# A change to a kernel

A Trainium2 kernel in Tile for eight cores. Each change is traced through the code before it is run; then its result is given, and at the end why.

## The inputs

From the reference program:

~~~python
D_MODEL = 1024
BATCH = 1
SEQ = 512
DEPTH = 2
N_EVEN = (DEPTH + 1) // 2
N_ODD = DEPTH // 2
D_FF = 2816
POOL_WINDOWS = (2, 4, 8, 16)
POOL_GROUPS = len(POOL_WINDOWS)
POOL_DIM = D_MODEL // 2
POOL_GROUP_DIM = POOL_DIM // POOL_GROUPS
MLA_HEADS = 8
QK_NOPE_DIM = D_MODEL // 16
QK_ROPE_DIM = D_MODEL // 32
QK_HEAD_DIM = QK_NOPE_DIM + QK_ROPE_DIM
V_HEAD_DIM = D_MODEL // 16
Q_LORA_RANK = 3 * D_MODEL // 8
KV_LORA_RANK = D_MODEL // 4
ROPE_THETA = 10000.0
Q_BLOCK = 128
MIX_IN_EVEN = POOL_DIM + Q_LORA_RANK + KV_LORA_RANK + QK_ROPE_DIM
MIX_OUT_EVEN = POOL_DIM + MLA_HEADS * V_HEAD_DIM
CONV_DIM = D_MODEL
CONV_WIDTH = 3
NORM_EPS = 1e-6
kernel_name = "hybrid_pool_mla_shortconv_macaron"
_drawn_inputs = setup_float32
def setup_float32(seed: int = 0) -> dict:
    key = jax.random.key(0)
    ks = iter(jax.random.split(key, 32))
    def dense(shape, fan_in):
        return jax.random.normal(next(ks), shape, jnp.float32) * (fan_in ** -0.5)
    def gain(shape):
        return 1.0 + 0.05 * jax.random.normal(next(ks), shape, jnp.float32)
    return {
        "x": jax.random.normal(next(ks), (BATCH, SEQ, D_MODEL), jnp.float32),
        "ffn1_norm": gain((DEPTH, D_MODEL)),
        "ffn1_w_gate": dense((DEPTH, D_MODEL, D_FF), D_MODEL),
        "ffn1_w_up": dense((DEPTH, D_MODEL, D_FF), D_MODEL),
        "ffn1_w_down": dense((DEPTH, D_FF, D_MODEL), D_FF),
        "mix_norm": gain((DEPTH, D_MODEL)),
        "ffn2_norm": gain((DEPTH, D_MODEL)),
        "ffn2_w_gate": dense((DEPTH, D_MODEL, D_FF), D_MODEL),
        "ffn2_w_up": dense((DEPTH, D_MODEL, D_FF), D_MODEL),
        "ffn2_w_down": dense((DEPTH, D_FF, D_MODEL), D_FF),
        "a_w_in": dense((N_EVEN, D_MODEL, MIX_IN_EVEN), D_MODEL),
        "a_q_a_norm": gain((N_EVEN, Q_LORA_RANK)),
        "a_w_q_up": dense((N_EVEN, Q_LORA_RANK, MLA_HEADS * QK_HEAD_DIM), Q_LORA_RANK),
        "a_kv_a_norm": gain((N_EVEN, KV_LORA_RANK)),
        "a_w_kv_up": dense((N_EVEN, KV_LORA_RANK, MLA_HEADS * (QK_NOPE_DIM + V_HEAD_DIM)), KV_LORA_RANK),
        "a_q_head_norm": gain((N_EVEN, QK_HEAD_DIM)),
        "a_k_head_norm": gain((N_EVEN, QK_HEAD_DIM)),
        "a_w_pool": dense((N_EVEN, POOL_GROUPS, POOL_GROUP_DIM, POOL_GROUP_DIM), POOL_GROUP_DIM),
        "a_pool_scale": gain((N_EVEN, POOL_DIM)),
        "a_w_out": dense((N_EVEN, MIX_OUT_EVEN, D_MODEL), MIX_OUT_EVEN),
        "c_w_in": dense((N_ODD, D_MODEL, 3 * CONV_DIM), D_MODEL),
        "c_conv_w": dense((N_ODD, CONV_WIDTH, CONV_DIM), CONV_WIDTH),
        "c_w_out": dense((N_ODD, CONV_DIM, D_MODEL), CONV_DIM),
    }
def setup_float32(seed=0):
    import zlib
    import numpy as np
    out = dict(_drawn_inputs(seed))
    spreads = {}
    factors = {'a_q_a_norm': 8.0,
     'a_kv_a_norm': 5.918,
     'a_q_head_norm': 8.0,
     'a_k_head_norm': 8.0,
     'ffn2_norm': 7.751,
     'a_pool_scale': 7.855}
    for name, (base, spread) in spreads.items():
        noise = np.random.default_rng([zlib.crc32(name.encode()), seed]).standard_normal(out[name].shape)
        drawn = base * np.exp(spread * noise) if base else spread * noise
        out[name] = __import__('jax').numpy.asarray(drawn.astype(out[name].dtype))
    for name, factor in factors.items():
        out[name] = (out[name] * factor).astype(out[name].dtype)
    return out
def setup_inputs():
    return {k: jnp.asarray(v).astype(jnp.bfloat16) for k, v in setup_float32(0).items()}
~~~

## The kernel

This version passes the check below.

~~~python
import numpy as np
import ml_dtypes
import concourse.bass as bass
import concourse.tile as tile
from concourse import mybir
from concourse.expressions_rust import smin
BF = mybir.dt.bfloat16
HF = mybir.dt.float16
F32 = mybir.dt.float32
I32 = mybir.dt.int32
ALU = mybir.AluOpType
ACTF = mybir.ActivationFunctionType
AX = mybir.AxisListType
G8 = [list(range(8))]
ALL = ("core_a", "core_b", "hbm")
D = 1024
S = 512
NB = 4
T = S // NB
TO = T // 8
NT = T // 128
FFS = 352
EPS = 1e-6
LEAD = 4.0
FP = 384
U = T / 256.0
def input_shard_spec():
    col = (None, None, ALL)
    return {
        "ffn1_w_gate": col, "ffn1_w_up": col, "ffn1_w_down": (None, ALL, None),
        "ffn2_w_gate": col, "ffn2_w_up": col, "ffn2_w_down": (None, ALL, None),
        "a_w_q_up": col, "a_w_kv_up": col,
        "a_w_pool": (None, ("core_a", "core_b"), None, "hbm"),
        "a_pool_scale": (None, ALL),
        "c_conv_w": col,
        "c_w_out": (None, ALL, None),
    }
def _tables():
    bf = ml_dtypes.bfloat16
    pos = np.arange(S, dtype=np.float32)
    inv = (10000.0 ** (-np.arange(0, 32, 2, dtype=np.float32) / 32)).astype(np.float32)
    ang = pos[:, None] * inv[None, :]
    cos, sin = np.cos(ang).T, np.sin(ang).T
    rot = np.zeros((128, S // 128, 2, 32), np.float32)
    for t in range(S // 128):
        c, sn = cos.T[t * 128:(t + 1) * 128], sin.T[t * 128:(t + 1) * 128]
        rot[:, t, 0, 0:16], rot[:, t, 0, 16:32] = c, c
        rot[:, t, 1, 0:16], rot[:, t, 1, 16:32] = -sn, sn
    ident = np.eye(128, dtype=np.float32)
    q = np.arange(128)
    mask = np.where(q[None, :] <= q[:, None], 0.0, -1e30).astype(np.float32)
    band = np.zeros((4, 128, 3, 128), np.float32)
    for g, w in enumerate((2, 4, 8, 16)):
        for to in range(128):
            for ti in range(max(0, to - w + 1), to + 1):
                band[g, ti, 0, to] += 1.0 / min(to + 1, w)
                band[g, ti, 1, to] += 1.0 / w
            band[g, to, 0, to] -= 1.0
            band[g, to, 1, to] -= 1.0
            for ti in range(to - w + 1, 0):
                band[g, 128 + ti, 2, to] += 1.0 / w
    sel = np.zeros((128, 2, 32), np.float32)
    for i in range(32):
        sel[96 + i, 0, i] = 1.0
        sel[96 + i, 1, (i + 16) % 32] = 1.0
    cc = np.zeros((128, 8), np.float32)
    cc[:, 0] = 1.0 / 384
    cc[:, 1] = 1.0 / 256
    cb = np.concatenate([ident, mask, sel.reshape(128, 64), cc,
                         np.full((128, 128), 1.0 / D, np.float32)], axis=1)
    return (rot.reshape(128, -1), cb.astype(bf), ident,
            band.reshape(4 * 128, 384).astype(bf))
def kernel(tc, ins, outs):
    nc = tc.nc
    out = outs[0]
    V, A, PE, P, SP = nc.vector, nc.scalar, nc.tensor, nc.gpsimd, nc.sync
    t_rot, t_cb, t_id, t_band = _tables()
    d_rot = nc.inline_tensor(t_rot, name="t_rot")
    d_cb = nc.inline_tensor(t_cb, name="t_cb")
    d_id = nc.inline_tensor(t_id, name="t_id")
    d_band = nc.inline_tensor(t_band, name="t_band")
    from contextlib import ExitStack
    with ExitStack() as es:
        const = es.enter_context(tc.sbuf_pool(name="const", bufs=1))
        wp = es.enter_context(tc.sbuf_pool(name="wp", bufs=4))
        act = es.enter_context(tc.sbuf_pool(name="act", bufs=4))
        ex = es.enter_context(tc.sbuf_pool(name="ex", bufs=4))
        ps = es.enter_context(tc.psum_pool(name="ps", bufs=2))
        warm = const.tile([128, 1], F32, name="warm")
        V.memset(warm[:], 0.0)
        A.activation(out=warm[:], in_=warm[:], func=ACTF.Tanh)
        xt = []
        cb = const.tile([128, t_cb.shape[1]], BF, name="cb")
        def load_x(i):
            t = act.tile([128, D], BF, name="xtok", bufs=4)
            SP.dma_start(out=t[:], in_=ins["x"][0, i * 128:(i + 1) * 128, :])
            xt.append(t)
        W = {}
        paced = []
        def load(dst, src, after=None):
            if after is not None:
                V.tensor_copy(out=dst[tuple([slice(0, 1)] * len(dst.shape))], in_=after)
            SP.dma_start(out=dst, in_=src)
        def load_ffn(idx, pieces=2):
            l, f = divmod(idx, 2)
            n = "ffn%d" % (f + 1)
            st = 8 // pieces
            jobs = []
            for nm in ("gate", "up"):
                w = wp.tile([128, 8, FP], BF, name="w_" + nm)
                P.memset(w[:, :, FFS:], 0.0)
                src = ins[n + "_w_" + nm][l].rearrange("(k p) f -> p k f", p=128)
                for i in range(pieces):
                    jobs.append((w[:, i * st:(i + 1) * st, 0:FFS], src[:, i * st:(i + 1) * st, :]))
                W[idx, nm] = w
            w = wp.tile([128, 3, D], BF, name="w_down")
            src = ins[n + "_w_down"][l]
            jobs.append((w[:, 0:2, :], src[0:256, :].rearrange("(k p) f -> p k f", p=128)))
            jobs.append((w[0:96, 2, :], src[256:352, :]))
            W[idx, "down"] = w
            return jobs
        A.dma_start(out=cb[:], in_=d_cb[:, :])
        zz = const.tile([128, 512], BF, name="zz")
        V.memset(zz[:], 0.0)
        wz = ps.tile([128, 512], F32, name="g")
        for i in range(10):
            PE.matmul(wz[:], lhsT=zz[:, 0:128], rhs=zz[:], start=True, stop=True)
        load_x(0)
        load_x(1)
        gains_raw = const.tile([48, 128], BF, name="gains_raw")
        for j, nm in enumerate(("ffn1_norm", "mix_norm", "ffn2_norm")):
            A.dma_start(out=gains_raw[j * 16:(j + 1) * 16, :],
                        in_=ins[nm][:, :].rearrange("l (k p) -> (l k) p", p=128))
        for j in load_ffn(0):
            load(*j)
        load_x(2)
        load_x(3)
        pid = SP.partition_id()
        xo = const.tile([NB * TO, D], BF, name="xo")
        for b in range(NB):
            SP.dma_start(out=xo[b * TO:(b + 1) * TO, :], in_=ins["x"][0, bass.ds(pid * TO + b * T, TO), :])
        ident = cb[:, 0:128]
        identh = const.tile([128, 128], HF, name="identh")
        P.tensor_copy(out=identh[:], in_=ident)
        maskb = cb[:, 128:256]
        sel = cb[:, 256:320]
        ccol = cb[:, 320:328]
        onesm = cb[:, 328:456]
        g_ps = ps.tile([128, 48], BF, name="m")
        PE.transpose(g_ps[:], gains_raw[:], ident[0:48, 0:48])
        gains = const.tile([128, 3, 2, 8], F32, name="gains")
        V.tensor_copy(out=gains[:].rearrange("p a b c -> p (a b c)"), in_=g_ps[:])
        def gain(which, l):
            return gains[:, which, l, :]
        win = ins["a_w_in"][0].rearrange("(k p) f -> p k f", p=128)
        w_lat = const.tile([128, 8, 128], BF, name="w_lat")
        w_u = const.tile([128, 8, 128], BF, name="w_u")
        lat_off = smin(512 + pid * 128, 1184 - 128)
        SP.dma_start(out=w_lat[:], in_=win[:, :, bass.ds(lat_off, 128)])
        SP.dma_start(out=w_u[:], in_=win[:, :, bass.ds((pid // 2) * 128, 128)])
        w_q = const.tile([128, 3, 128], HF, name="w_q")
        wqr = const.tile([128, 3, 96], BF, name="wqr")
        SP.dma_start(out=wqr[:], in_=ins["a_w_q_up"][0].rearrange("(k p) f -> p k f", p=128))
        w_kv = const.tile([128, 2, 128], HF, name="w_kv")
        wkr = const.tile([128, 2, 128], BF, name="wkr")
        SP.dma_start(out=wkr[:], in_=ins["a_w_kv_up"][0].rearrange("(k p) f -> p k f", p=128))
        gl = const.tile([128, 5], BF, name="gl")
        SP.dma_start(out=gl[:, 0:3], in_=ins["a_q_a_norm"][0].rearrange("(k p) -> p k", p=128), allow_slow_non_contiguous=True)
        SP.dma_start(out=gl[:, 3:5], in_=ins["a_kv_a_norm"][0].rearrange("(k p) -> p k", p=128), allow_slow_non_contiguous=True)
        gh = const.tile([128, 2, 96], BF, name="gh")
        for j, nm in enumerate(("a_q_head_norm", "a_k_head_norm")):
            SP.dma_start(out=gh[:, j, :], in_=ins[nm][0:1, :].partition_broadcast(128).rearrange("p o d -> p (o d)"))
        psc = const.tile([64, 1], BF, name="psc")
        SP.dma_start(out=psc[:], in_=ins["a_pool_scale"][0].rearrange("(p o) -> p o", o=1), allow_slow_non_contiguous=True)
        rot = const.tile([128, S // 128, 2, 32], F32, name="rot")
        SP.dma_start(out=rot[:].rearrange("p a b c -> p (a b c)"), in_=d_rot[:, :])
        band = const.tile([128, 3, 128], BF, name="band")
        SP.dma_start(out=band[:], in_=d_band[bass.ds((pid // 2) * 128, 128), :].rearrange("p (a b) -> p a b", a=3))
        w_pool = const.tile([128, 64], BF, name="w_pool")
        SP.dma_start(out=w_pool[:], in_=ins["a_w_pool"][0, 0])
        w_out = const.tile([128, D], BF, name="w_out")
        SP.dma_start(out=w_out[0:64, :], in_=ins["a_w_out"][0, bass.ds(pid * 64, 64), :])
        SP.dma_start(out=w_out[64:128, :], in_=ins["a_w_out"][0, bass.ds(pid * 64 + 512, 64), :])
        glf = const.tile([128, 5], F32, name="glf")
        gqk = const.tile([128, 64], F32, name="gqk")
        gr = const.tile([128, 2, 2, 32], F32, name="gr")
        rt = const.tile([128, 2, S // 128, 2, 32], F32, name="rt")
        pscf = const.tile([64, 1], F32, name="pscf")
        xres = []
        utok = const.tile([128, 4, 64], HF, name="utok")
        kT = const.tile([96, S], HF, name="kT")
        vtok = const.tile([128, 4, 64], BF, name="vtok")
        cu = const.tile([128, S + 2], F32, name="cu")
        def prep():
            P.memset(cu[:, 0:2], 0.0)
            P.tensor_copy(out=glf[:], in_=gl[:])
            for k in range(3):
                P.tensor_scalar(out=w_q[:, k, 0:96], in0=wqr[:, k, :], scalar1=glf[:, k:k + 1], scalar2=None, op0=ALU.mult)
            P.tensor_copy(out=w_q[:, :, 96:112], in_=w_q[:, :, 80:96])
            P.tensor_copy(out=w_q[:, :, 112:128], in_=w_q[:, :, 64:80])
            for k in range(2):
                P.tensor_scalar(out=w_kv[:, k, :], in0=wkr[:, k, :], scalar1=glf[:, 3 + k:4 + k], scalar2=None, op0=ALU.mult)
            P.tensor_copy(out=pscf[:], in_=psc[:])
            c = float(96 ** -0.5)
            P.tensor_tensor(out=gqk[:], in0=gh[:, 0, 0:64], in1=gh[:, 1, 0:64], op=ALU.mult)
            P.tensor_scalar(out=gqk[:], in0=gqk[:], scalar1=c, scalar2=None, op0=ALU.mult)
            P.tensor_copy(out=gr[:, :, 0, :], in_=gh[:, :, 64:96])
            P.tensor_copy(out=gr[:, :, 1, 0:16], in_=gh[:, :, 80:96])
            P.tensor_copy(out=gr[:, :, 1, 16:32], in_=gh[:, :, 64:80])
            P.tensor_scalar(out=gr[:, 0], in0=gr[:, 0], scalar1=c, scalar2=None, op0=ALU.mult)
            for j in range(2):
                for t in range(S // 128):
                    P.tensor_tensor(out=rt[:, j, t], in0=rot[:, t], in1=gr[:, j], op=ALU.mult)
        CW = {}
        def load_conv():
            cin = ins["c_w_in"][0].rearrange("(k p) (j f) -> p k j f", p=128, j=3)
            cw = const.tile([128, 8, 3, 128], BF, name="cw")
            co = const.tile([128, D], BF, name="co")
            cvb = const.tile([128, 3], BF, name="cvb")
            SP.dma_start(out=cvb[:], in_=ins["c_conv_w"][0].rearrange("j p -> p j"), allow_slow_non_contiguous=True)
            cv = const.tile([128, 3], F32, name="cv")
            P.tensor_copy(out=cv[:], in_=cvb[:])
            CW.update(cw=cw, co=co, cv=cv)
            return [(cw[:, :, j, :], cin[:, :, j, bass.ds(pid * 128, 128)]) for j in range(3)] + [(co[:], ins["c_w_out"][0])]
        def rsqrt(dst, src, shape, tag):
            y = act.tile(shape, F32, name="rq_y" + tag)
            a = act.tile(shape, F32, name="rq_a" + tag)
            ix = tuple([slice(None)] * len(shape))
            V.tensor_scalar(out=y[ix].bitcast(I32), in0=src.bitcast(I32), scalar1=-0.5, scalar2=float(0x5F111077),
                            op0=ALU.mult, op1=ALU.add)
            V.tensor_tensor(out=a[ix], in0=y[ix], in1=y[ix], op=ALU.mult)
            V.tensor_tensor(out=a[ix], in0=a[ix], in1=src, op=ALU.mult)
            V.scalar_tensor_tensor(out=a[ix], in0=a[ix], scalar=-2.2533052, in1=a[ix], op0=ALU.add, op1=ALU.mult)
            V.scalar_tensor_tensor(out=dst, in0=a[ix], scalar=2.28251879, in1=y[ix], op0=ALU.add, op1=ALU.mult)
        def a2a(b, y):
            r = ex.tile([128, 8, 8 * TO], HF, name="recv")
            with tc.collective(replica_groups=G8, shared_outs=[r[:]], sems=1, stream="s%d" % b) as cc:
                inc = cc.remote_dma_broadcast_einops(r[:], y[:].rearrange("p s c t -> p s (c t)"),
                                                     remote_sem=cc.sems[0], rearrange="R P S F -> S P R F")
                cc.wait_inc(cc.sems[0], inc, acquire=[r[:]])
            return r
        def ag(b, src, shape, name, bufs=4):
            r = ex.tile(shape, BF if name == "fin" else HF, name=name, bufs=bufs)
            with tc.collective(replica_groups=G8, shared_outs=[r[:]], sems=1, stream="s%d" % b) as cc:
                inc = cc.remote_dma_broadcast_einops(r[:], src, remote_sem=cc.sems[0], repeat="R P F -> S P R F")
                cc.wait_inc(cc.sems[0], inc, acquire=[r[:]])
            return r
        def project(b, ktiles):
            y = ex.tile([128, 8, 8, TO], HF, name="ysend")
            for cp in range(2):
                yp = ps.tile([128, 4, T], F32, name="y")
                for j in range(4):
                    c = 4 * cp + j
                    for i, (w, rhs) in enumerate(ktiles):
                        PE.matmul(yp[:, j, :], lhsT=w(c), rhs=rhs, start=i == 0, stop=i == len(ktiles) - 1)
                o = y[:, :, 4 * cp:4 * cp + 4, :].rearrange("p s c t -> p c s t")
                i_ = yp[:].rearrange("p c (s t) -> p c s t", t=TO)
                A.activation(out=o, in_=i_, func=ACTF.Copy)
                if cp == 0:
                    yield 4 * len(ktiles) * 0.134 * U, 0.0, False
            r = a2a(b, y)
            yield 4 * len(ktiles) * 0.134 * U, 3.5, True
            return r
        def reduce_norm(b, recv, scale, g, norm=True):
            sp = ps.tile([128, 8 * TO], F32, name="m")
            for s in range(8):
                PE.matmul(sp[:], lhsT=ident, rhs=recv[:, s, :], start=s == 0, stop=s == 7)
            x = xres[b]
            xf = x[:].rearrange("p c t -> p (c t)")
            V.scalar_tensor_tensor(out=xf, in0=sp[:], scalar=scale, in1=xf, op0=ALU.mult, op1=ALU.add)
            for _ in range(2):
                if paced:
                    load(*paced.pop(0), after=xf[0:1, 0:1])
            if not norm:
                yield 1.1 * U, 0.8, True
                return None
            sq = act.tile([128, 8, TO], BF, name="sq")
            A.activation(out=sq[:].rearrange("p c t -> p (c t)"), in_=xf, func=ACTF.Square)
            xg = act.tile([128, 8, TO], F32, name="xg")
            V.tensor_tensor(out=xg[:], in0=x[:], in1=g.unsqueeze(2).to_broadcast([128, 8, TO]), op=ALU.mult)
            yield 1.1 * U, 1.2, True
            mp = ps.tile([128, TO], F32, name="m")
            for c in range(8):
                PE.matmul(mp[:], lhsT=onesm, rhs=sq[:, c, :], start=c == 0, stop=c == 7)
            ms = act.tile([128, TO], F32, name="ms")
            V.tensor_scalar(out=ms[:], in0=mp[:], scalar1=EPS, scalar2=None, op0=ALU.add)
            rs = act.tile([128, TO], F32, name="rs")
            rsqrt(rs[:], ms[:], [128, TO], "n")
            hn = act.tile([128, 8, TO], HF, name="hn")
            V.tensor_tensor(out=hn[:], in0=xg[:], in1=rs[:].unsqueeze(1).to_broadcast([128, 8, TO]), op=ALU.mult)
            r = ag(b, hn[:].rearrange("p c t -> p (c t)"), [128, 8, 8 * TO], "hnall")
            yield 0.25, 4.5, False
            v = r[:].rearrange("p s (k t) -> p s k t", t=TO)
            return lambda k, lo=0, n=8: v[:, lo:lo + n, k, :]
        def ffn(b, idx, hn):
            h = act.tile([128, 3, T], BF, name="h")
            wg, wu, wd = W[idx, "gate"], W[idx, "up"], W[idx, "down"]
            gp = ps.tile([128, 3, T], F32, name="g")
            up = ps.tile([128, 3, T], F32, name="u")
            for w, p in ((wg, gp), (wu, up)):
                for t in range(3):
                    for k in range(8):
                        PE.matmul(p[:, t, :], lhsT=w[:, k, t * 128:(t + 1) * 128], rhs=hn(k), start=k == 0, stop=k == 7)
                    if t < 2 or p is gp:
                        yield 1.07 * U, 0.0, False
            th = act.tile([128, 3, T], F32, name="th", bufs=2)
            A.activation(out=th[:], in_=gp[:], func=ACTF.Tanh, scale=0.5)
            V.scalar_tensor_tensor(out=th[:], in0=th[:], scalar=1.0, in1=gp[:], op0=ALU.add, op1=ALU.mult)
            V.tensor_tensor(out=h[:], in0=th[:], in1=up[:], op=ALU.mult)
            yield 1.07 * U, 1.5, False
            kt = [(lambda c, t=t, M=M: wd[:M, t, c * 128:(c + 1) * 128], h[:M, t, :]) for t, M in enumerate((128, 128, 96))]
            return (yield from project(b, kt))
        def mixer_a(b, hn):
            lp = ps.tile([128, T], F32, name="g")
            for k in range(8):
                PE.matmul(lp[:], lhsT=w_lat[:, k, :], rhs=hn(k), start=k == 0, stop=k == 7)
            ls = act.tile([128, T], HF, name="ls")
            A.activation(out=ls[:], in_=lp[:], func=ACTF.Copy)
            L = ag(b, ls[:], [128, 8, T], "lat")
            yield 1.07 * U, 0.0, False
            up = ps.tile([128, T], F32, name="u")
            for k in range(8):
                PE.matmul(up[:], lhsT=w_u[:, k, :], rhs=hn(k), start=k == 0, stop=k == 7)
            ut = act.tile([128, T], HF, name="ut")
            V.tensor_copy(out=ut[:], in_=up[:])
            yield 1.07 * U, 0.6, False
            wp_ = ps.tile([128, NT, 64], F32, name="y")
            for tt in range(NT):
                PE.matmul(wp_[:, tt, :], lhsT=ut[:, tt * 128:(tt + 1) * 128], rhs=w_pool[:], start=True, stop=True)
            V.tensor_copy(out=utok[:, b * NT:(b + 1) * NT, :], in_=wp_[:])
            yield 0.1, 0.6, False
            po = ps.tile([64, T], F32, name="u")
            for tt in range(NT):
                gi = b * NT + tt
                o = po[:, tt * 128:(tt + 1) * 128]
                PE.matmul(o, lhsT=utok[:, gi, :], rhs=band[:, 0 if gi == 0 else 1, :], start=True, stop=gi == 0)
                if gi:
                    PE.matmul(o, lhsT=utok[:, gi - 1, :], rhs=band[:, 2, :], start=False, stop=True)
            cat = act.tile([128, T], BF, name="cat")
            V.tensor_scalar(out=cat[0:64, :], in0=po[:], scalar1=pscf[:], scalar2=None, op0=ALU.mult)
            yield 0.15, 2.0, False
            sqL = act.tile([128, 5, T], BF, name="sqL", bufs=2)
            A.activation(out=sqL[:], in_=L[:, 0:5, :], func=ACTF.Square)
            qT = act.tile([96, T], HF, name="qT")
            fq = []
            for tt in range(NT):
                ts = slice(tt * 128, (tt + 1) * 128)
                gi = b * NT + tt
                kp = ps.tile([128, 192], F32, name="y")
                for j in range(2):
                    PE.matmul(kp[:, 0:128], lhsT=L[:, 3 + j, ts], rhs=w_kv[:, j, :], start=j == 0, stop=j == 1)
                PE.matmul(kp[:, 128:192], lhsT=L[:, 5, ts], rhs=sel, start=True, stop=True)
                qp = ps.tile([128, 128], F32, name="u")
                for k in range(3):
                    PE.matmul(qp[:], lhsT=L[:, k, ts], rhs=w_q[:, k, :], start=k == 0, stop=k == 2)
                acc = act.tile([128, 3], F32, name="acc")
                jk = act.tile([128, 96], BF, name="jk")
                c = float(96 ** -0.5)
                A.activation(out=jk[:, 0:64], in_=kp[:, 0:64], func=ACTF.Square, scale=c, accum_out=acc[:, 0:1])
                A.activation(out=jk[:, 64:96], in_=kp[:, 128:160], func=ACTF.Square, scale=c, accum_out=acc[:, 1:2])
                jq = act.tile([128, 96], BF, name="jq")
                A.activation(out=jq[:], in_=qp[:, 0:96], func=ACTF.Square, scale=c, accum_out=acc[:, 2:3])
                qt = act.tile([128, 96], HF, name="qt")
                q2 = act.tile([128, 2, 32], F32, name="q2")
                V.tensor_tensor(out=q2[:], in0=qp[:, 64:128].rearrange("p (a c) -> p a c", a=2), in1=rt[:, 0, gi], op=ALU.mult)
                V.tensor_tensor(out=qt[:, 0:64], in0=qp[:, 0:64], in1=gqk[:], op=ALU.mult)
                V.tensor_tensor(out=qt[:, 64:96], in0=q2[:, 0, :], in1=q2[:, 1, :], op=ALU.add)
                yield 0.55, 0.8, True
                sp = ps.tile([128, 2], F32, name="m")
                for k in range(3):
                    PE.matmul(sp[:, 0:1], lhsT=sqL[:, k, ts], rhs=ccol[:, 0:1], start=k == 0, stop=k == 2)
                for j in range(2):
                    PE.matmul(sp[:, 1:2], lhsT=sqL[:, 3 + j, ts], rhs=ccol[:, 1:2], start=j == 0, stop=j == 1)
                X = act.tile([128, 3], F32, name="X")
                F = act.tile([128, 4], F32, name="F")
                e = act.tile([128, 2], F32, name="e")
                V.tensor_scalar(out=e[:], in0=sp[:], scalar1=EPS, scalar2=None, op0=ALU.add)
                V.scalar_tensor_tensor(out=X[:, 1:2], in0=acc[:, 1:2], scalar=EPS, in1=e[:, 1:2], op0=ALU.add, op1=ALU.mult)
                V.scalar_tensor_tensor(out=X[:, 0:1], in0=e[:, 0:1], scalar=EPS, in1=acc[:, 2:3], op0=ALU.mult, op1=ALU.add)
                V.tensor_tensor(out=X[:, 1:2], in0=X[:, 1:2], in1=acc[:, 0:1], op=ALU.add)
                V.tensor_copy(out=X[:, 2:3], in_=e[:, 1:2])
                rsqrt(F[:, 0:3], X[:], [128, 3], "c")
                V.scalar_tensor_tensor(out=F[:, 3:4], in0=F[:, 1:2], scalar=F[:, 2:3], in1=X[:, 2:3], op0=ALU.mult, op1=ALU.mult)
                kt = act.tile([128, 96], HF, name="kt")
                k2 = act.tile([128, 2, 32], F32, name="k2")
                V.scalar_tensor_tensor(out=k2[:], in0=kp[:, 128:192].rearrange("p (a c) -> p a c", a=2), scalar=F[:, 3:4],
                                       in1=rt[:, 1, gi], op0=ALU.mult, op1=ALU.mult)
                V.tensor_tensor(out=kt[:, 64:96], in0=k2[:, 0, :], in1=k2[:, 1, :], op=ALU.add)
                A.activation(out=kt[:, 0:64], in_=kp[:, 0:64], func=ACTF.Copy, scale=F[:, 1:2])
                A.activation(out=vtok[:, gi, :], in_=kp[:, 64:128], func=ACTF.Copy, scale=F[:, 2:3])
                fq.append(F)
                yield 0.2, 3.2, True
                tq = ps.tile([96, 2, 128], HF, name="m")
                PE.transpose(tq[:, 0, :], qt[:], identh[:])
                PE.transpose(tq[:, 1, :], kt[:], identh[:])
                V.tensor_copy(out=qT[:, ts], in_=tq[:, 0, :])
                V.tensor_copy(out=kT[:, gi * 128:(gi + 1) * 128], in_=tq[:, 1, :])
                yield 0.15, 0.6, True
            ap_ = ps.tile([128, T], F32, name="m")
            pts = []
            for tt in range(NT):
                gi = b * NT + tt
                n = gi + 1
                sc = ps.tile([128, n * 128], F32, name="g")
                qs = qT[:, tt * 128:(tt + 1) * 128]
                PE.matmul(sc[:], lhsT=qs, rhs=kT[:, 0:n * 128], start=True, stop=False)
                PE.matmul(sc[:, gi * 128:], lhsT=ident, rhs=maskb, start=False, stop=True)
                nm = act.tile([128, 4], F32, name="nm")
                V.reduce_max(out=nm[:, 0:1], in_=sc[:], axis=AX.X)
                V.scalar_tensor_tensor(out=nm[:, 1:2], in0=nm[:, 0:1], scalar=-1.0, in1=fq[tt][:, 0:1], op0=ALU.mult, op1=ALU.mult)
                pe = act.tile([128, n * 128], BF, name="pe", bufs=3)
                A.activation(out=pe[:], in_=sc[:], func=ACTF.Exp, bias=nm[:, 1:2], scale=fq[tt][:, 0:1], accum_out=nm[:, 2:3])
                V.reciprocal(nm[:, 3:4], nm[:, 2:3])
                dg = act.tile([128, 128], BF, name="dg", bufs=3)
                V.tensor_scalar(out=dg[:], in0=ident, scalar1=nm[:, 3:4], scalar2=None, op0=ALU.mult)
                pts.append((pe, dg, n))
                yield 0.15 * n, 0.0 if tt < NT - 1 else 1.8, True
            for tt in range(NT):
                pe, dg, n = pts[tt]
                pt = ps.tile([128, n, 128], F32, name="u")
                for j in range(n):
                    PE.matmul(pt[:, j, :], lhsT=pe[:, j * 128:(j + 1) * 128], rhs=dg[:], start=True, stop=True)
                pb = act.tile([128, n, 128], BF, name="pb", bufs=2)
                if tt % 2:
                    V.tensor_copy(out=pb[:], in_=pt[:])
                else:
                    A.activation(out=pb[:], in_=pt[:], func=ACTF.Copy)
                pts[tt] = (pb, n)
            yield 0.4, 0.6, True
            for tt in range(NT):
                pb, n = pts[tt]
                for j in range(n):
                    PE.matmul(ap_[64:128, tt * 128:(tt + 1) * 128], lhsT=vtok[:, j, :], rhs=pb[:, j, :],
                              start=j == 0, stop=j == n - 1)
            A.activation(out=cat[64:128, :], in_=ap_[64:128, :], func=ACTF.Copy)
            yield 0.4, 0.5, True
            return (yield from project(b, [(lambda c: w_out[:, c * 128:(c + 1) * 128], cat[:])]))
        def mixer_c(b, hn):
            if b == 0:
                pass
            cw, co, cv = CW["cw"], CW["co"], CW["cv"]
            pt = []
            for j, tag in ((1, "g"), (2, "u"), (0, "g")):
                p = ps.tile([128, T], F32, name=tag)
                for k in range(8):
                    PE.matmul(p[:], lhsT=cw[:, k, j, :], rhs=hn(k), start=k == 0, stop=k == 7)
                pt.append(p)
                yield 1.07 * U, 0.0 if j else 1.5, False
            gcs = act.tile([128, T], F32, name="gcs")
            A.activation(out=gcs[:], in_=pt[0][:], func=ACTF.Copy)
            o = 2 + b * T
            V.tensor_tensor(out=cu[:, o:o + T], in0=gcs[:], in1=pt[1][:], op=ALU.mult)
            yc = act.tile([128, T], F32, name="yc")
            V.tensor_scalar(out=yc[:], in0=cu[:, o - 2:o - 2 + T], scalar1=cv[:, 0:1], scalar2=None, op0=ALU.mult)
            V.scalar_tensor_tensor(out=yc[:], in0=cu[:, o - 1:o - 1 + T], scalar=cv[:, 1:2], in1=yc[:], op0=ALU.mult, op1=ALU.add)
            V.scalar_tensor_tensor(out=yc[:], in0=cu[:, o:o + T], scalar=cv[:, 2:3], in1=yc[:], op0=ALU.mult, op1=ALU.add)
            zc = act.tile([128, T], BF, name="zc")
            V.tensor_tensor(out=zc[:], in0=yc[:], in1=pt[2][:], op=ALU.mult)
            return (yield from project(b, [(lambda c: co[:, c * 128:(c + 1) * 128], zc[:])]))
        def start(b):
            hn0 = act.tile([128, 8, T], HF, name="hn0", bufs=2)
            for tt in range(NT):
                x = xt[b * NT + tt]
                junk = act.tile([128, D], BF, name="junk", bufs=1)
                ss = act.tile([128, 2], F32, name="ss")
                if tt % 2 == 0:
                    A.activation(out=junk[:], in_=x[:], func=ACTF.Square, accum_out=ss[:, 0:1])
                else:
                    V.tensor_tensor_reduce(out=junk[:], in0=x[:], in1=x[:], op0=ALU.mult, op1=ALU.add,
                                           scale=1.0, scalar=0.0, accum_out=ss[:, 0:1])
                V.tensor_scalar(out=ss[:, 0:1], in0=ss[:, 0:1], scalar1=1.0 / D, scalar2=EPS, op0=ALU.mult, op1=ALU.add)
                rsqrt(ss[:, 1:2], ss[:, 0:1], [128, 1], "s")
                dx = act.tile([128, 128], HF, name="dx")
                V.tensor_scalar(out=dx[:], in0=ident, scalar1=ss[:, 1:2], scalar2=None, op0=ALU.mult)
                for h2, tag in ((0, "u"), (1, "y")):
                    tp = ps.tile([128, 4, 128], F32, name=tag)
                    for k in range(4):
                        kk = h2 * 4 + k
                        PE.matmul(tp[:, k, :], lhsT=x[:, kk * 128:(kk + 1) * 128], rhs=dx[:], start=True, stop=True)
                    o = hn0[:, h2 * 4:h2 * 4 + 4, tt * 128:(tt + 1) * 128]
                    if h2 == 0:
                        V.tensor_tensor(out=o, in0=tp[:], in1=gain(0, 0)[:, 0:4].unsqueeze(2).to_broadcast([128, 4, 128]), op=ALU.mult)
                    else:
                        for k in range(4):
                            A.activation(out=o[:, k, :], in_=tp[:, k, :], func=ACTF.Copy, scale=gain(0, 0)[:, 4 + k:5 + k])
            yield 1.0, 0.0, False
            return lambda k: hn0[:, k, :]
        def residual():
            op = ps.tile([128, 8, NB * TO], BF, name="m")
            for k in range(8):
                PE.transpose(op[:, k, :], xo[:, k * 128:(k + 1) * 128], ident[0:NB * TO, 0:NB * TO])
            for b in range(NB):
                xr = const.tile([128, 8, TO], F32, name="xres%d" % b)
                V.tensor_copy(out=xr[:], in_=op[:, :, b * TO:(b + 1) * TO])
                xres.append(xr)
        def finish(b):
            TP = max(TO, 32)
            xb = act.tile([128, 8, TP], BF, name="xb")
            if TP > TO:
                V.memset(xb[:], 0.0)
            V.tensor_copy(out=xb[:, :, 0:TO], in_=xres[b][:])
            q = 128 // TP
            w = 8 // q
            tp = ps.tile([128, w, 128], BF, name="m")
            for k in range(8):
                PE.transpose(tp[k // w * TP:k // w * TP + TP, k % w, :], xb[:, k, :], ident, tile_position=(0, k // w * TP))
            xs = act.tile([128, w * 128], BF, name="xs")
            V.tensor_copy(out=xs[:], in_=tp[:].rearrange("p c t -> p (c t)"))
            r = ag(b, xs[:], [128, 8, w * 128], "fin", 2)
            o = out[0, b * T:(b + 1) * T, :].rearrange("(s p) d -> p s d", s=8)
            for j in range(q):
                (SP if j % 2 else A).dma_start(out=o[:, :, j * w * 128:(j + 1) * w * 128], in_=r[j * TP:j * TP + TO, :, :])
            yield 0.5, 2.0, True
        def block(b):
            hn = yield from start(b)
            if b == 0:
                prep()
                paced.extend(load_ffn(1) + load_ffn(2) + load_conv() + load_ffn(3))
            rc = yield from ffn(b, 0, hn)
            if b == 0:
                residual()
            hn = yield from reduce_norm(b, rc, 0.25, gain(1, 0))
            rc = yield from mixer_a(b, hn)
            hn = yield from reduce_norm(b, rc, 1.0, gain(2, 0))
            rc = yield from ffn(b, 1, hn)
            hn = yield from reduce_norm(b, rc, 0.25, gain(0, 1))
            rc = yield from ffn(b, 2, hn)
            hn = yield from reduce_norm(b, rc, 0.25, gain(1, 1))
            rc = yield from mixer_c(b, hn)
            hn = yield from reduce_norm(b, rc, 1.0, gain(2, 1))
            rc = yield from ffn(b, 3, hn)
            yield from reduce_norm(b, rc, 0.25, None, norm=False)
            yield from finish(b)
        with tc.manual_schedule(engines={mybir.EngineType.PE}):
            now = 0.0
            live = [[0.0, False, b, block(b), 0.0] for b in range(NB)]
            while live:
                ready = [e for e in live if e[0] <= now + 1e-9]
                if not ready:
                    now = min(e[0] for e in live)
                    continue
                e = min(ready, key=lambda e: (not e[1], e[4] + LEAD * e[2]))
                try:
                    cost, lat, urgent = next(e[3])
                    now += cost
                    e[0], e[1] = now + lat, urgent
                    e[4] += cost
                except StopIteration:
                    live.remove(e)
~~~

## The check

Each version is built for the chip and then run in the instruction-level simulator with its race detector on. The run must end, and the outputs must be finite and agree with the reference within bounds. A version can fail by a data race, a semaphore race, a deadlock, NaN or inf, wrong values, a read of memory that it has not written, or a refusal by the build. The simulator fills memory that was never written with NaN and refuses most reads of bytes that still belong to an earlier tile. Tile gives a tile its slot at its first write; tiles of one tag take their slots in the order in which the code first writes them, while other ready work may be reordered; a deadlock over slots is found when the kernel is built.

## Change 1, to the kernel above

~~~diff
--- before.py
+++ after.py
@@ -21,9 +21,11 @@
 NT = T // 128
 FFS = 352
 EPS = 1e-6
-LEAD = 4.0
+LEAD = 1.0
+XC = 0.73
+BG, EV, URG, SPLIT, JOIN = 1, 2, 3, 4, 5
 FP = 384
-U = T / 256.0
+MM = 0.067
 def input_shard_spec():
     col = (None, None, ALL)
     return {
@@ -257,9 +259,10 @@
                 i_ = yp[:].rearrange("p c (s t) -> p c s t", t=TO)
                 A.activation(out=o, in_=i_, func=ACTF.Copy)
                 if cp == 0:
-                    yield 4 * len(ktiles) * 0.134 * U, 0.0, False
+                    yield 4 * len(ktiles) * MM, [("A", .48)], BG
+            yield 4 * len(ktiles) * MM, [("A", .48)], EV
             r = a2a(b, y)
-            yield 4 * len(ktiles) * 0.134 * U, 3.5, True
+            yield 0.0, [("X", XC)], URG
             return r
         def reduce_norm(b, recv, scale, g, norm=True):
             sp = ps.tile([128, 8 * TO], F32, name="m")
@@ -268,17 +271,18 @@
             x = xres[b]
             xf = x[:].rearrange("p c t -> p (c t)")
             V.scalar_tensor_tensor(out=xf, in0=sp[:], scalar=scale, in1=xf, op0=ALU.mult, op1=ALU.add)
+            nl = min(2, len(paced))
             for _ in range(2):
                 if paced:
                     load(*paced.pop(0), after=xf[0:1, 0:1])
             if not norm:
-                yield 1.1 * U, 0.8, True
+                yield 8 * MM, [("V", .2)], URG
                 return None
             sq = act.tile([128, 8, TO], BF, name="sq")
             A.activation(out=sq[:].rearrange("p c t -> p (c t)"), in_=xf, func=ACTF.Square)
             xg = act.tile([128, 8, TO], F32, name="xg")
             V.tensor_tensor(out=xg[:], in0=x[:], in1=g.unsqueeze(2).to_broadcast([128, 8, TO]), op=ALU.mult)
-            yield 1.1 * U, 1.2, True
+            yield 8 * MM, [("V", .2), ("A", .2), ("V", .2)] + [("W", 1.1)] * nl, URG
             mp = ps.tile([128, TO], F32, name="m")
             for c in range(8):
                 PE.matmul(mp[:], lhsT=onesm, rhs=sq[:, c, :], start=c == 0, stop=c == 7)
@@ -288,8 +292,9 @@
             rsqrt(rs[:], ms[:], [128, TO], "n")
             hn = act.tile([128, 8, TO], HF, name="hn")
             V.tensor_tensor(out=hn[:], in0=xg[:], in1=rs[:].unsqueeze(1).to_broadcast([128, 8, TO]), op=ALU.mult)
+            yield 0.15, [("V", .085)] * 6 + [("V", .2)], EV
             r = ag(b, hn[:].rearrange("p c t -> p (c t)"), [128, 8, 8 * TO], "hnall")
-            yield 0.25, 4.5, False
+            yield 0.0, [("X", XC)], 0
             v = r[:].rearrange("p s (k t) -> p s k t", t=TO)
             return lambda k, lo=0, n=8: v[:, lo:lo + n, k, :]
         def ffn(b, idx, hn):
@@ -301,13 +306,15 @@
                 for t in range(3):
                     for k in range(8):
                         PE.matmul(p[:, t, :], lhsT=w[:, k, t * 128:(t + 1) * 128], rhs=hn(k), start=k == 0, stop=k == 7)
-                    if t < 2 or p is gp:
-                        yield 1.07 * U, 0.0, False
-            th = act.tile([128, 3, T], F32, name="th", bufs=2)
-            A.activation(out=th[:], in_=gp[:], func=ACTF.Tanh, scale=0.5)
-            V.scalar_tensor_tensor(out=th[:], in0=th[:], scalar=1.0, in1=gp[:], op0=ALU.add, op1=ALU.mult)
+                    if p is up and t == 0:
+                        th = act.tile([128, 3, T], F32, name="th", bufs=2)
+                        A.activation(out=th[:], in_=gp[:], func=ACTF.Tanh, scale=0.5)
+                        V.scalar_tensor_tensor(out=th[:], in0=th[:], scalar=1.0, in1=gp[:], op0=ALU.add, op1=ALU.mult)
+                        yield 8 * MM, [("A", .4), ("V", .47)], BG
+                    elif p is gp or t < 2:
+                        yield 8 * MM, [], BG
             V.tensor_tensor(out=h[:], in0=th[:], in1=up[:], op=ALU.mult)
-            yield 1.07 * U, 1.5, False
+            yield 8 * MM, [("V", .47)], 0
             kt = [(lambda c, t=t, M=M: wd[:M, t, c * 128:(c + 1) * 128], h[:M, t, :]) for t, M in enumerate((128, 128, 96))]
             return (yield from project(b, kt))
         def mixer_a(b, hn):
@@ -316,19 +323,20 @@
                 PE.matmul(lp[:], lhsT=w_lat[:, k, :], rhs=hn(k), start=k == 0, stop=k == 7)
             ls = act.tile([128, T], HF, name="ls")
             A.activation(out=ls[:], in_=lp[:], func=ACTF.Copy)
+            yield 8 * MM, [("A", .16)], EV
             L = ag(b, ls[:], [128, 8, T], "lat")
-            yield 1.07 * U, 0.0, False
+            yield 0.0, [("X", XC)], SPLIT
             up = ps.tile([128, T], F32, name="u")
             for k in range(8):
                 PE.matmul(up[:], lhsT=w_u[:, k, :], rhs=hn(k), start=k == 0, stop=k == 7)
             ut = act.tile([128, T], HF, name="ut")
-            V.tensor_copy(out=ut[:], in_=up[:])
-            yield 1.07 * U, 0.6, False
+            A.activation(out=ut[:], in_=up[:], func=ACTF.Copy)
+            yield 8 * MM, [("A", .16)], 0
             wp_ = ps.tile([128, NT, 64], F32, name="y")
             for tt in range(NT):
                 PE.matmul(wp_[:, tt, :], lhsT=ut[:, tt * 128:(tt + 1) * 128], rhs=w_pool[:], start=True, stop=True)
-            V.tensor_copy(out=utok[:, b * NT:(b + 1) * NT, :], in_=wp_[:])
-            yield 0.1, 0.6, False
+            A.activation(out=utok[:, b * NT:(b + 1) * NT, :], in_=wp_[:], func=ACTF.Copy)
+            yield 0.04, [("A", .15)], 0
             po = ps.tile([64, T], F32, name="u")
             for tt in range(NT):
                 gi = b * NT + tt
@@ -338,7 +346,7 @@
                     PE.matmul(o, lhsT=utok[:, gi - 1, :], rhs=band[:, 2, :], start=False, stop=True)
             cat = act.tile([128, T], BF, name="cat")
             V.tensor_scalar(out=cat[0:64, :], in0=po[:], scalar1=pscf[:], scalar2=None, op0=ALU.mult)
-            yield 0.15, 2.0, False
+            yield 0.15, [("V", .15)], JOIN
             sqL = act.tile([128, 5, T], BF, name="sqL", bufs=2)
             A.activation(out=sqL[:], in_=L[:, 0:5, :], func=ACTF.Square)
             qT = act.tile([96, T], HF, name="qT")
@@ -365,7 +373,7 @@
                 V.tensor_tensor(out=q2[:], in0=qp[:, 64:128].rearrange("p (a c) -> p a c", a=2), in1=rt[:, 0, gi], op=ALU.mult)
                 V.tensor_tensor(out=qt[:, 0:64], in0=qp[:, 0:64], in1=gqk[:], op=ALU.mult)
                 V.tensor_tensor(out=qt[:, 64:96], in0=q2[:, 0, :], in1=q2[:, 1, :], op=ALU.add)
-                yield 0.55, 0.8, True
+                yield 0.65, [("A", .5), ("A", .15), ("A", .15), ("A", .15)], URG
                 sp = ps.tile([128, 2], F32, name="m")
                 for k in range(3):
                     PE.matmul(sp[:, 0:1], lhsT=sqL[:, k, ts], rhs=ccol[:, 0:1], start=k == 0, stop=k == 2)
@@ -389,14 +397,13 @@
                 A.activation(out=kt[:, 0:64], in_=kp[:, 0:64], func=ACTF.Copy, scale=F[:, 1:2])
                 A.activation(out=vtok[:, gi, :], in_=kp[:, 64:128], func=ACTF.Copy, scale=F[:, 2:3])
                 fq.append(F)
-                yield 0.2, 3.2, True
+                yield 0.1, [("V", .07)] * 9 + [("V", .13), ("V", .13), ("A", .15)], URG
                 tq = ps.tile([96, 2, 128], HF, name="m")
                 PE.transpose(tq[:, 0, :], qt[:], identh[:])
                 PE.transpose(tq[:, 1, :], kt[:], identh[:])
                 V.tensor_copy(out=qT[:, ts], in_=tq[:, 0, :])
                 V.tensor_copy(out=kT[:, gi * 128:(gi + 1) * 128], in_=tq[:, 1, :])
-                yield 0.15, 0.6, True
-            ap_ = ps.tile([128, T], F32, name="m")
+                yield 0.15, [("V", .15), ("V", .15)], URG
             pts = []
             for tt in range(NT):
                 gi = b * NT + tt
@@ -414,7 +421,7 @@
                 dg = act.tile([128, 128], BF, name="dg", bufs=3)
                 V.tensor_scalar(out=dg[:], in0=ident, scalar1=nm[:, 3:4], scalar2=None, op0=ALU.mult)
                 pts.append((pe, dg, n))
-                yield 0.15 * n, 0.0 if tt < NT - 1 else 1.8, True
+                yield 0.07 * n + .07, [("V", .07 + .13 * n), ("V", .07), ("A", .25 + .08 * n), ("V", .07), ("V", .16)], URG
             for tt in range(NT):
                 pe, dg, n = pts[tt]
                 pt = ps.tile([128, n, 128], F32, name="u")
@@ -426,14 +433,15 @@
                 else:
                     A.activation(out=pb[:], in_=pt[:], func=ACTF.Copy)
                 pts[tt] = (pb, n)
-            yield 0.4, 0.6, True
+            yield 0.08 * gi + .08, [("A", .1 + .09 * n)], URG
+            ap_ = ps.tile([128, T], F32, name="m")
             for tt in range(NT):
                 pb, n = pts[tt]
                 for j in range(n):
                     PE.matmul(ap_[64:128, tt * 128:(tt + 1) * 128], lhsT=vtok[:, j, :], rhs=pb[:, j, :],
                               start=j == 0, stop=j == n - 1)
             A.activation(out=cat[64:128, :], in_=ap_[64:128, :], func=ACTF.Copy)
-            yield 0.4, 0.5, True
+            yield 0.07 * n, [("A", .16)], URG
             return (yield from project(b, [(lambda c: w_out[:, c * 128:(c + 1) * 128], cat[:])]))
         def mixer_c(b, hn):
             if b == 0:
@@ -445,7 +453,7 @@
                 for k in range(8):
                     PE.matmul(p[:], lhsT=cw[:, k, j, :], rhs=hn(k), start=k == 0, stop=k == 7)
                 pt.append(p)
-                yield 1.07 * U, 0.0 if j else 1.5, False
+                yield 8 * MM, [] if j else [("A", .16), ("V", .2), ("V", .2), ("V", .26), ("V", .26), ("V", .2)], BG if j else 0
             gcs = act.tile([128, T], F32, name="gcs")
             A.activation(out=gcs[:], in_=pt[0][:], func=ACTF.Copy)
             o = 2 + b * T
@@ -483,7 +491,7 @@
                     else:
                         for k in range(4):
                             A.activation(out=o[:, k, :], in_=tp[:, k, :], func=ACTF.Copy, scale=gain(0, 0)[:, 4 + k:5 + k])
-            yield 1.0, 0.0, False
+            yield .5, [("V", .6), ("A", .5)], 0
             return lambda k: hn0[:, k, :]
         def residual():
             op = ps.tile([128, 8, NB * TO], BF, name="m")
@@ -510,7 +518,7 @@
             o = out[0, b * T:(b + 1) * T, :].rearrange("(s p) d -> p s d", s=8)
             for j in range(q):
                 (SP if j % 2 else A).dma_start(out=o[:, :, j * w * 128:(j + 1) * w * 128], in_=r[j * TP:j * TP + TO, :, :])
-            yield 0.5, 2.0, True
+            yield 0.0, [], 0
         def block(b):
             hn = yield from start(b)
             if b == 0:
@@ -532,18 +540,61 @@
             yield from reduce_norm(b, rc, 0.25, None, norm=False)
             yield from finish(b)
         with tc.manual_schedule(engines={mybir.EngineType.PE}):
+            free = {"A": 0.0, "V": 0.0, "X": 0.0}
+            def ops(t, todo):
+                for eng, d in todo:
+                    if eng == "W":
+                        free["X"] = max(free["X"], t + 1.5) + d
+                    elif eng == "X":
+                        t = max(free["X"], t + 0.5) + d
+                        free["X"] = t
+                        t += 0.35
+                    else:
+                        t = max(t, free[eng]) + d
+                        free[eng] = t
+                        t += 0.13
+                return t
+            class Run:
+                pass
+            live = []
             now = 0.0
-            live = [[0.0, False, b, block(b), 0.0] for b in range(NB)]
+            lock = None
+            for b in range(NB):
+                e = Run()
+                e.b, e.gen, e.t, e.bg, e.kind, e.done, e.split = b, block(b), 0.0, 0.0, 0, 0.0, 0.0
+                e.need = False
+                live.append(e)
+            runs = list(live)
             while live:
-                ready = [e for e in live if e[0] <= now + 1e-9]
+                able = [e for e in live if (not e.need or lock in (None, e)) and (e.b < 2 or e.done or runs[e.b - 2].done > 4)]
+                ready = [e for e in able if e.t <= now + 1e-9]
                 if not ready:
-                    now = min(e[0] for e in live)
+                    now = min(e.t for e in able)
                     continue
-                e = min(ready, key=lambda e: (not e[1], e[4] + LEAD * e[2]))
+                e = min(ready, key=lambda e: (e.kind != EV, e.t if e.kind == EV else 0.0, e.kind != URG, e.kind != BG,
+                                              e.done + LEAD * e.b))
+                if e.need:
+                    lock = None if lock is e else e
                 try:
-                    cost, lat, urgent = next(e[3])
-                    now += cost
-                    e[0], e[1] = now + lat, urgent
-                    e[4] += cost
+                    cost, todo, kind = next(e.gen)
                 except StopIteration:
                     live.remove(e)
+                    continue
+                t0 = e.t if e.kind == EV else now
+                now += cost
+                e.done += cost
+                end = ops(t0 if cost == 0 else now, todo)
+                if kind == BG:
+                    e.bg = max(e.bg, end)
+                    e.t = now
+                elif kind == SPLIT:
+                    e.split = end
+                    e.t = now
+                else:
+                    e.t = max(end, e.bg)
+                    e.need = kind == JOIN or (e.need and lock is e)
+                    if kind == JOIN:
+                        e.t = max(e.t, e.split)
+                        kind = URG
+                e.kind = kind
+            print("MODEL", now)
~~~

### Trace

1. Hunks in diff order.
 - Constants: `LEAD` 1.0, new `XC`, `BG, EV, URG, SPLIT, JOIN`, `MM`; `U` removed.
 - `project`: an `EV` yield is added between the second evacuation of `yp` (tag `y`) and `a2a`.
 - `reduce_norm`: `nl` counted; new yield before `ag`.
 - `ffn`: Tanh and the first vector op on `gp` (tag `g`) move to just after the first third of `up` (tag `u`).
 - `mixer_a`: yield before the `lat` gather; `ut` and `utok` copies move to ScalarE; `JOIN` yield; `tile()` call of `ap_` (tag `m`) moved down.
 - `mixer_c`, `start`, `finish`: yield values only.
 - Scheduler loop: new priority, a start gate for blocks 2 and 3, and a lock. It alters the TensorE program order over the four blocks.

2. Names and Python. With T=128, NT=1 and TO=16, every `U` use is replaced in the diff. `0.08 * gi + .08` and `.09 * n` come after loops that set `gi` and `n`. `free` has keys A, V, X, and "W" is handled before `free[eng]` is indexed. All yields are triples. `finish` still yields, then StopIteration removes the entry and `continue` skips the unpacked values. Nothing is undefined.

3. New operands. `A.activation(out=ut[:], in_=up[:], func=ACTF.Copy)` reads fp32 PSUM and writes fp16 SBUF; `utok[:, b:b+1, :]` has shape [128,1,64], as does `wp_`. The Trainium skill's PSUM page lets ScalarE read PSUM, and the 4-byte rule concerns writes into PSUM, not into SBUF. Legal.

4. PSUM slots: four tags, two buffers, eight banks. TensorE order is fixed, so a tile held while its own later matmuls are still to come is dangerous. Which tiles span yields?
 - `gp`: three yields in its loop, readers traced after `up` t=0.
 - `up` in `ffn`: yields at t=0 and t=1.
 - `kp` (tag `y`): one yield, its readers needing `sp` from the next stage.
 - `pt` in `mixer_c`: `g`, `u`, `g`.
 Every other PSUM tile gets its readers before the next yield.

5. Can three blocks hold partial `gp` tiles? A block enters `ffn` with kind 0, from `yield 0.0, [("X", XC)], 0` or from `start`. Inside, each yield between the matmul groups is `BG` and sets `e.t = now`, so that block is ready at once. The key `e.kind != BG` ranks it above every kind-0 block. EV and URG blocks can cut in, but reach another `ffn` only through kind 0. So at most one `ffn` or `mixer_c` is part-way through its matmuls; one `g` and one `u` slot remain for `sc`, `qp` and `pt`, whose readers need no later matmul. No cycle.

6. `project` is `BG` too and may arise from a URG mixer while an `ffn` is part-way. It holds only `yp`, evacuated before its yield. It leads to EV and URG stages using tag `m`. The bound of step 5 stands.

7. Two `kp` tiles held at once would fill tag `y` and block `project`. `JOIN` sets `e.need = True`. Next pick: lock None becomes e, the `kp` matmuls run, and the URG yield keeps `need` since `lock is e`. Next pick: `lock = None if lock is e else e` clears it, then `sp` and the `kp` readers are traced, and `need` becomes False. Another block with `need` is outside `able` meanwhile. One `kp` at most; the other `y` slot circulates. `sqL` (two buffers) is made inside the same locked span.

8. Can `able` be empty, making `min` fail? The lock holder is always able. Blocks 2 and 3 depend on `runs[e.b - 2].done > 4`; blocks 0 and 1 never wait on the gate. `runs` keeps finished entries. Not empty while work remains.

9. `hn0` has two buffers. Block 2 starts once block 0 has done > 4: 0.5 + 6·0.536 = 3.716 at the end of the `ffn` matmuls, 4.52 after the first half of `project`. Thus block 0's last read of `hn0` is already issued. Block 3 mirrors block 1.

10. `mixer_c` holds `g`, `u`, `g` at its last yield, of kind 0, with `gcs` traced later. A new `gp` may then wait for a slot. The releasing ops are `gcs` on ScalarE and `zc` on VectorE, which need only matmuls already issued, plus `cu` columns of the previous block. That wait closes without a later matmul.

11. Cross-block data: `utok[:, gi - 1]`, `kT[:, 0:n * 128]`, `vtok` and `cu[:, o - 2]` must be traced by block b−1 first. Could a smaller `LEAD` let block b overtake? The key is `e.done + LEAD * e.b`. Early picks: start 0, start 1, `ffn` 0, `ffn` 1, project 0 (key 3.7 against 4.7), start 2 (key 2), project 1. After the first norm, block 0 has key 6.0, block 1 has 7.0; blocks 2 and 3 follow at 8.0 and 9.0. In the mixer a gap of block 0, about 0.29, admits one 0.536 stage of block 1, and then block 0 is ready with the lower key. X, A and V in `free` are served in call order, so a follower's `split` time is not earlier. `tq` writes `kT` one stage before `sc`, and a follower must take the lock after the leader's `sp` stage. In `mixer_c` the leader becomes ready before the follower's three stages and delay end. The order b−1, b holds as far as the hand trace goes.

12. Paced loads: 6 + 6 + 4 + 6 = 22 jobs, two per norm, so `ffn` 1 needs three norms, `ffn` 2 six, `mixer_c` eight, `ffn` 3 eleven. Before block 0's `ffn` 1 (done about 9.7), blocks 0, 1 and 2 have normed and block 0 twice: at least four. At `ffn` 2 (about 15.2) the others lag by 1 to 3 units, giving around nine. Later uses have more margin, and the smaller lead brings other blocks' norms earlier. No weight is used before its load is traced.

13. Collectives. `a2a` and the `ag` calls of `reduce_norm` and `mixer_a` now follow an EV yield, but the program is the same on all cores, and each block keeps its stream `s%d`. `recv`, `hnall`, `lat` and `ysend` have four buffers, one outstanding per block. Semaphore waits are unchanged inside each `with`. `th` (two buffers) is written after `up` t=0; only one `ffn` is partial, so its reader is never stuck behind a second.

14. `ap_` moving down changes only the `tile()` call; its first write was already there.

15. Weighing: no certain fault. The riskiest access is block b's read of `kT`, `utok` and `cu` written by block b−1, closed by `e.done + LEAD * e.b` with equal stage lists; next is `gp` held across yields, closed by `e.kind != BG`. The forecast is a pass, with the remaining risk in a slot cycle or overtaking that the hand trace did not reach.

Verdict before the run: it passes the check (chance of passing: 82 in 100).

### Result

The version passed the check.

## Why change 1 passed

A near version deadlocked:

~~~text
concourse.bass_interp.DeadlockException: Deadlock detected!
Tile hn0_259 (needed by I-278, InstTensorTensor from kernel.py::490) is waiting for a slot of tag 'hn0' (without tag= or offset=, a tile's tag is its name) of pool 'act' (bufs=2); all of that tag's slots are held by hn0_201, hn0_230.
Tile u_364 (needed by I-408, InstMatmult from kernel.py::308) is waiting for a slot of tag 'u' (without tag= or offset=, a tile's tag is its name) of pool 'ps' (bufs=2); all of that tag's slots are held by u_273, u_302.
If the tiles on a line above must be live at the same time, raise bufs= for their tag or give some of them another tag.
[cut]
~~~

From that version to this one:

~~~diff
--- before.py
+++ after.py
@@ -405,5 +405,4 @@
                 V.tensor_copy(out=kT[:, gi * 128:(gi + 1) * 128], in_=tq[:, 1, :])
                 yield 0.15, [("V", .15), ("V", .15)], URG
-            ap_ = ps.tile([128, T], F32, name="m")
             pts = []
             for tt in range(NT):
@@ -436,4 +435,5 @@
                 pts[tt] = (pb, n)
             yield 0.08 * gi + .08, [("A", .1 + .09 * n)], URG
+            ap_ = ps.tile([128, T], F32, name="m")
             for tt in range(NT):
                 pb, n = pts[tt]
@@ -559,14 +559,21 @@
             live = []
             now = 0.0
+            lock = None
             for b in range(NB):
                 e = Run()
                 e.b, e.gen, e.t, e.bg, e.kind, e.done, e.split = b, block(b), 0.0, 0.0, 0, 0.0, 0.0
+                e.need = False
                 live.append(e)
+            runs = list(live)
             while live:
-                ready = [e for e in live if e.t <= now + 1e-9]
+                able = [e for e in live if (not e.need or lock in (None, e)) and (e.b < 2 or e.done or runs[e.b - 2].done > 4)]
+                ready = [e for e in able if e.t <= now + 1e-9]
                 if not ready:
-                    now = min(e.t for e in live)
+                    now = min(e.t for e in able)
                     continue
-                e = min(ready, key=lambda e: (e.kind != EV, e.t if e.kind == EV else 0.0, e.kind != URG, e.done + LEAD * e.b))
+                e = min(ready, key=lambda e: (e.kind != EV, e.t if e.kind == EV else 0.0, e.kind != URG, e.kind != BG,
+                                              e.done + LEAD * e.b))
+                if e.need:
+                    lock = None if lock is e else e
                 try:
                     cost, todo, kind = next(e.gen)
@@ -586,4 +593,5 @@
                 else:
                     e.t = max(end, e.bg)
+                    e.need = kind == JOIN or (e.need and lock is e)
                     if kind == JOIN:
                         e.t = max(e.t, e.split)
~~~

It holds because blocks 2 and 3 cannot start early. `hn0` has `bufs=2`, and blocks 0 and 1 hold both slots until their first `ffn` has read them. The gate `(e.b < 2 or e.done or runs[e.b - 2].done > 4)` opens only after 0.5 + 6·0.536 + 0.804 = 4.52 of the earlier block, when every matmul on its `hn0` is already in TensorE's order.

The near version lacked it. `start` yields `[("V", .6), ("A", .5)]`, so in its model block 0 is not ready until 1.86 and block 1 later still. Starts 2 and 3, at t = 0, are picked first, at 1.0 and 1.5. Their transposing matmuls fill `u`. The message shows the rest: I-278, the vector op that would empty such a tile, waits for `hn0_259` while `hn0_201` and `hn0_230` hold the slots; I-408, an `ffn` matmul, waits for `u_364` while `u_273` and `u_302` are held. Counting tiles and instructions in the order the code makes them, each start takes 29 numbers (`hn0_201`, `hn0_230`, `hn0_259`) and its `u` tile comes 14 after its `hn0`, so `u_273` and `u_302` are the tiles of starts 2 and 3; the same count makes `u_364` block 0's `up` and I-408 its first matmul. `hn0` is freed only after that matmul: a cycle, found at build.

The deciding rule, a slot is held until its readers run and TensorE's order is fixed, comes from the code and message. Before change 1, `yield 1.0, 0.0, False` with `LEAD = 4.0` ran block 0's `ffn` straight after its start.

On a chip. No chip run of this version is shown, and a pass in the simulator leaves that open.

The trace in hindsight. Step 9 decides it: 3.716 and 4.52 recompute, and it names the two `hn0` buffers and the gate. It does not follow what an open gate would do to tag `u`. Step 15 ranks the order of `kT`, `utok` and `cu` as riskier, which the near run does not bear out. Step 11's block order ("as far as the hand trace goes") and step 12's "around nine" norms are estimates; the pass settles them for the build and simulator only. What happens without the lock of step 7 alone, or without `e.kind != BG` alone, is not run.

To carry over. When a hand scheduler changes the order of TensorE work, check for each pool tag with fewer buffers than blocks that no later block's first write that finds all of that tag's slots held, and the PSUM tiles waiting on it, is ordered ahead of the matmuls that free a slot for it.
